# A change to a kernel

A Trainium2 kernel in Tile. Each change is traced through the code before it is run; then its result is given, and at the end why.

## The inputs

From the reference program:

~~~python
D_MODEL = 1024
BATCH = 1
SEQ = 512
DEPTH = 1
HEAD_DIM = 64
RWKV_HEADS = 8
RWKV_WIDTH = RWKV_HEADS * HEAD_DIM
ATT_Q_HEADS = 8
ATT_KV_HEADS = 2
ATT_GROUP = ATT_Q_HEADS // ATT_KV_HEADS
ATT_WIDTH = ATT_Q_HEADS * HEAD_DIM
KV_WIDTH = ATT_KV_HEADS * HEAD_DIM
WINDOW = 128
BLOCK = 128
DECAY_LORA = 32
ICLR_LORA = 32
GATE_LORA = 96
D_FF = 2816
N_BRANCH = 2
RMS_EPS = 1e-6
GN_EPS = 64e-5
RWKV_COLS = 3 * RWKV_WIDTH + DECAY_LORA + ICLR_LORA + GATE_LORA
ATT_COLS = ATT_WIDTH + 2 * KV_WIDTH
GATE_COLS = N_BRANCH * D_MODEL
IN_COLS = RWKV_COLS + ATT_COLS + GATE_COLS
kernel_name = "rwkv7_swa_sink_macaron_hybrid"
_first_inputs = setup_inputs
_narrow_inputs = setup_inputs
~~~

The reference program's inputs, by name, type and shape:

~~~text
x: float32 [1, 512, 1024]
ffn1_norm: float32 [1, 1024]
ffn1_w_gate: float32 [1, 1024, 2816]
ffn1_w_up: float32 [1, 1024, 2816]
ffn1_w_down: float32 [1, 2816, 1024]
mix_norm: float32 [1, 1024]
w_in: float32 [1, 1024, 4512]
rwkv_mu: float32 [1, 1696]
rwkv_w0: float32 [1, 512]
rwkv_w_lora_up: float32 [1, 32, 512]
rwkv_a0: float32 [1, 512]
rwkv_a_lora_up: float32 [1, 32, 512]
rwkv_g_lora_up: float32 [1, 96, 512]
rwkv_k_k: float32 [1, 512]
rwkv_k_a: float32 [1, 512]
rwkv_r_k: float32 [1, 8, 64]
rwkv_ln_w: float32 [1, 512]
rwkv_ln_b: float32 [1, 512]
attn_q_norm: float32 [1, 64]
attn_k_norm: float32 [1, 64]
attn_sinks: float32 [1, 8]
w_branch_rwkv: float32 [1, 512, 1024]
w_branch_attn: float32 [1, 512, 1024]
w_out: float32 [1, 1024, 1024]
ffn2_norm: float32 [1, 1024]
ffn2_w_gate: float32 [1, 1024, 2816]
ffn2_w_up: float32 [1, 1024, 2816]
ffn2_w_down: float32 [1, 2816, 1024]
final_norm: float32 [1, 1024]
~~~

## The kernel

This version passes the check below.

~~~python
from contextlib import ExitStack, contextmanager
import concourse.bass as bass
import concourse.tile as tile
from concourse import mybir
from concourse._compat import with_exitstack
from concourse.masks import make_identity
F32 = mybir.dt.float32
F32R = mybir.dt.float32r
U8 = mybir.dt.uint8
AF = mybir.ActivationFunctionType
ALU = mybir.AluOpType
AX = mybir.AxisListType
P = 128
T = 512
RW = 512
D = 1024
KT = D // P
DFF = 2816
FT = DFF // P
HALVES = ((0, 12), (12, 10))
HD = 64
C = 64
NCH = T // C
NB = T // P
DECAY = 0.6065306597126334
RMS_EPS = 1e-6
GN_EPS = 64e-5
NEG = -1.0e30
TINY = 1.0e-24
COL_R, COL_K, COL_V, COL_L = 0, 512, 1024, 1536
COL_Q, COL_AK, COL_AV, COL_GR, COL_GA = 1696, 2208, 2336, 2464, 3488
WU = 512
WB = {"a": (4, 4, 4), "b": (3, 3, 3)}
JOBS = ("k0 r0 v0 K V q0 k1 r1 v1 q1 g0 k2 r2 v2 g1 q2 g2 k3 r3 v3 g3 q3 "
        + " ".join([f"g{c}" for c in range(4, 16)] + [f"b{c}" for c in range(8)])).split()
STEPS = "p0 c p1 w0 a1 p2 w1 a2 p3 a3 w2 w3".split()
RATIO = 1.5
class InOrder:
    def __init__(self, tc, engine):
        self.tc, self.engine = tc, engine
    def __getattr__(self, name):
        f = getattr(self.engine, name)
        return lambda *a, **k: self.tc.keep_in_program_order(f(*a, **k))
class Interleaved:
    def __init__(self, pe, ahead):
        self.pe, self.ahead, self.credit = pe, ahead, 0.0
    def spend(self, ns):
        self.credit += RATIO * ns
        while self.credit > 0:
            self.credit -= next(self.ahead, 1e9)
    def matmul(self, out, lhsT, rhs, **k):
        self.pe.matmul(out, lhsT=lhsT, rhs=rhs, **k)
        self.spend(4 * max(_free(lhsT), _free(rhs)) / 2.4)
    def transpose(self, out, in_, ident):
        self.pe.transpose(out, in_, ident)
        self.spend(_free(in_) / 2.4)
def _free(a):
    n = 1
    for d in a.shape[1:]:
        n *= d
    return n
@with_exitstack
def hybrid_layer_kernel(
    ctx: ExitStack,
    tc: tile.TileContext,
    x, ffn1_norm, ffn1_w_gate, ffn1_w_up, ffn1_w_down, mix_norm, w_in,
    rwkv_mu, rwkv_w0, rwkv_w_lora_up, rwkv_a0, rwkv_a_lora_up, rwkv_g_lora_up,
    rwkv_k_k, rwkv_k_a, rwkv_r_k, rwkv_ln_w, rwkv_ln_b,
    attn_q_norm, attn_k_norm, attn_sinks,
    w_branch_rwkv, w_branch_attn, w_out,
    ffn2_norm, ffn2_w_gate, ffn2_w_up, ffn2_w_down, final_norm,
    out,
    dbg=None,
):
    nc = tc.nc
    v, s, g, pe, dma = nc.vector, nc.scalar, nc.gpsimd, nc.tensor, nc.sync
    ALLP = slice(0, P)
    const = ctx.enter_context(tc.tile_pool(name="const", bufs=1))
    big = ctx.enter_context(tc.tile_pool(name="big", bufs=1))
    wpool = ctx.enter_context(tc.tile_pool(name="wpool", bufs=4))
    gp = ctx.enter_context(tc.tile_pool(name="gp", bufs=1))
    dram = ctx.enter_context(tc.tile_pool(name="dram", bufs=1, space=bass.MemoryType.DRAM))
    cur = {}
    ps = ctx.enter_context(tc.tile_pool(name="ps", bufs=4, space=bass.MemoryType.PSUM))
    def debug(name, ap):
        if dbg is not None and name in dbg:
            dma.dma_start(out=dbg[name], in_=ap)
    BUFS = {"g": 10, "w": 10, "t": 4, "hl": 4, "sm": 2, "fs": 2, "pt": 2, "AR": 2, "UV": 2, "GT": 2, "X": 2, "Zq": 2, "GI": 2,
            "bv": 2, "qn": 2, "S": 3, "tb": 2, "gt": 1, "xt": 4, "P1": 1, "rq": 2, "rd": 2, "Z": 2, "YT": 2, "h": 24, "mg": 16, "o": 1}
    def slot(tag="g", shape=(P, T), dtype=F32, name=None):
        pool = gp if tag in ("g", "t", "hl", "sm", "fs", "gt") else cur["p"]
        return pool.tile(list(shape), dtype, tag=tag, name=name or tag, bufs=BUFS.get(tag, 1))
    @contextmanager
    def phase(name):
        with tc.tile_pool(name=name, bufs=1) as p_:
            cur["p"] = p_
            yield
    def psmm(st="a"):
        return ps.tile([P, T], F32, tag="mm" + st, name="mm", bufs=1)
    def pssm(st="a"):
        return ps.tile([P, T], F32, tag="sm" + st, name="sm", bufs=3)
    def load_raw(src, nk, nc_, st):
        raw = wpool.tile([P, WU], F32, tag="wr" + st, name="wr", bufs=WB[st][0])
        dma.dma_start(out=raw[:, :nk * nc_].rearrange("p (k c) -> p k c", c=nc_), in_=src)
        return raw
    def split_w(raw, nk, nc_, st):
        n = nk * nc_
        nb = WB[st]
        hi = wpool.tile([P, WU], F32R, tag="wh" + st, name="wh", bufs=nb[1])
        lo = wpool.tile([P, WU], F32R, tag="wl" + st, name="wl", bufs=nb[2])
        s.copy(out=hi[:, :n], in_=raw[:, :n])
        v.tensor_tensor(out=lo[:, :n], in0=raw[:, :n], in1=hi[:, :n].bitcast(F32), op=ALU.subtract)
        return (hi[:, :n].rearrange("p (k c) -> p k c", c=nc_),
                lo[:, :n].rearrange("p (k c) -> p k c", c=nc_))
    def load_cols(w, c0, ncols, k0=0, k1=KT, st="a", raws=None):
        r = []
        view = None if raws else w.rearrange("(k p) c -> p k c", p=P)
        step = WU // ncols
        for k in range(k0, k1, step):
            n = min(step, k1 - k)
            raw = raws.pop(0) if raws else load_raw(view[:, k:k + n, c0:c0 + ncols], n, ncols, st)
            hi, lo = split_w(raw, n, ncols, st)
            r += [(hi[:, i, :], lo[:, i, :]) for i in range(n)]
        return r
    def mm3(acc, lhs, rhs, first=True, last=True):
        n = len(lhs)
        for k in range(n):
            (ah, al), (bh, bl) = lhs[k], rhs[k]
            pe.matmul(acc, lhsT=ah, rhs=bh, start=(first and k == 0), stop=False)
            pe.matmul(acc, lhsT=ah, rhs=bl, start=False, stop=False)
            pe.matmul(acc, lhsT=al, rhs=bh, start=False, stop=(last and k == n - 1))
    def split(src, hi, lo):
        s.copy(out=hi, in_=src)
        v.tensor_tensor(out=lo, in0=src, in1=hi.bitcast(F32), op=ALU.subtract)
    ident = const.tile([P, P], F32, name="ident")
    make_identity(nc, ident)
    ones = const.tile([P, P], F32, name="ones")
    g.memset(ones, 1.0)
    bones = const.tile([P, P], F32, name="bones")
    g.memset(bones, 0.0)
    g.memset(bones[0:HD, 0:HD], 1.0)
    g.memset(bones[HD:P, HD:P], 1.0)
    eps_rms = const.tile([P, 1], F32, name="eps_rms")
    g.memset(eps_rms, RMS_EPS)
    ffn1 = phase("ffn1")
    ffn1.__enter__()
    xv = x[0].rearrange("(b p) d -> p b d", p=P)
    fn1 = slot("fn1", (P, P))
    dma.dma_start(out=fn1[0:KT, :], in_=ffn1_norm[0].rearrange("(n p) -> n p", p=P))
    xtok = []
    first = {}
    def load_x(j):
        t_ = slot("xt", (P, NB, 2 * P))
        dma.dma_start(out=t_, in_=xv[:, :, j * 2 * P:(j + 1) * 2 * P])
        xtok.append(t_)
    def load_first(which, w, u, st):
        view = w.rearrange("(k p) c -> p k c", p=P)
        first.setdefault(which, []).append(load_raw(view[:, 4 * u:4 * u + 4, 0:P], 4, P, st))
    load_x(0)
    load_first("g", ffn1_w_gate[0], 0, "a")
    load_x(1)
    load_first("u", ffn1_w_up[0], 0, "b")
    load_x(2)
    load_x(3)
    load_first("g", ffn1_w_gate[0], 1, "a")
    load_first("u", ffn1_w_up[0], 1, "b")
    vps = pssm()
    pe.transpose(vps[:, 0:KT], fn1[0:KT, :], ident[0:KT, 0:KT])
    fn1c = const.tile([P, KT], F32, name="fn1c")
    v.tensor_copy(out=fn1c, in_=vps[:, 0:KT])
    xT = [slot("g", name="xT") for k in range(KT)]
    x1d = dram.tile([D, T], F32, name="x1d")
    xh = [big.tile([P, T], F32R, name=f"xh{k}") for k in range(KT)]
    xl = [big.tile([P, T], F32R, name=f"xl{k}") for k in range(KT)]
    xhl = list(zip(xh, xl))
    rs = big.tile([P, T], F32, name="rs")
    def gain_split(k, src, gcol):
        a = s.activation(xh[k], src, AF.Copy, scale=gcol)
        return a, v.scalar_tensor_tensor(out=xl[k], in0=src, scalar=gcol, in1=xh[k].bitcast(F32),
                                         op0=ALU.mult, op1=ALU.subtract)
    ssq_acc = {}
    def ssq_add(k, src, e=None):
        sq = slot("t")
        s.activation(sq, src, AF.Square)
        if k == 0:
            ssq_acc["t"] = sq
        else:
            o = slot("t")
            e = e or (v if k in (1, 3, 5, 7) else g)
            e.tensor_tensor(out=o, in0=ssq_acc["t"], in1=sq, op=ALU.add)
            ssq_acc["t"] = o
    def newton(var, y0, o, tag="t", add=None):
        t_ = slot(tag)
        s.activation(t_, y0, AF.Square)
        if add is None:
            v.tensor_tensor(out=t_, in0=var, in1=t_, op=ALU.mult)
        else:
            v.scalar_tensor_tensor(out=t_, in0=var, scalar=add, in1=t_, op0=ALU.add, op1=ALU.mult)
        v.scalar_tensor_tensor(out=o, in0=t_, scalar=-3.0, in1=y0, op0=ALU.add, op1=ALU.mult)
    def rs_finish():
        p_ = pssm()
        pe.matmul(p_, lhsT=ones, rhs=ssq_acc["t"], start=True, stop=True)
        var = slot("t")
        s.activation(var, p_, AF.Identity, scale=1.0 / D, bias=eps_rms)
        y0 = slot("t")
        s.activation(y0, var, AF.Abs_reciprocal_sqrt)
        m_ = slot("t")
        newton(var, y0, m_)
        v.tensor_scalar(out=rs, in0=m_, scalar1=-0.5, scalar2=None, op0=ALU.mult)
    pe, v, s = (InOrder(tc, e) for e in (nc.tensor, nc.vector, nc.scalar))
    pgu = [pssm("a"), pssm("b")]
    wgu = [[], []]
    def first_split(j):
        wgu[j] += load_cols(None, 0, P, 0, 4, st="ab"[j], raws=first["gu"[j]])
    def first_mm(k):
        for j in (0, 1):
            mm3(pgu[j], wgu[j][k:k + 1], xhl[k:k + 1], first=(k == 0), last=(k + 1 == KT))
    for k in range(KT):
        p_ = psmm("ab"[k % 2])
        for b in range(NB):
            pe.transpose(p_[:, b * P:(b + 1) * P], xtok[k // 2][:, b, (k % 2) * P:(k % 2 + 1) * P], ident)
        if k % 2:
            s.copy(out=xT[k], in_=p_)
        else:
            v.tensor_copy(out=xT[k], in_=p_)
        started = gain_split(k, xT[k], fn1c[:, k:k + 1])
        if k in (0, 1, 3, 4):
            first_split(1 - k % 2 if k > 2 else k)
        if k > 1:
            first_mm(k - 2)
        if k == KT - 1:
            nextw = [load_cols(ffn1_w_gate[0], P, P), load_cols(ffn1_w_up[0], P, P, st="b")]
    for k in (KT - 2, KT - 1):
        first_mm(k)
    pe, v, s = nc.tensor, nc.vector, nc.scalar
    later = ExitStack()
    for i_ in started:
        later.enter_context(tc.issue_after(i_.ins))
    for k in range(KT):
        ssq_add(k, xT[k], v)
    rs_finish()
    cen = const.tile([P, HD], F32, name="cen")
    for h in (0, 1):
        v.tensor_scalar(out=cen[h * HD:(h + 1) * HD, :], in0=ident[h * HD:(h + 1) * HD, h * HD:(h + 1) * HD],
                        scalar1=-1.0 / HD, scalar2=None, op0=ALU.add)
    gmask = const.tile([P, 3, C], F32, name="gmask")
    g.memset(gmask, 1.0)
    for h in (0, 1):
        sl = gmask[h * HD:(h + 1) * HD]
        for a_, op_ in ((0, ALU.is_gt), (1, ALU.is_ge)):
            g.affine_select(out=sl[:, a_, :], in_=sl[:, a_, :], compare_op=op_, fill=0.0,
                            base=0, channel_multiplier=-1, pattern=[[1, C]])
    mcur = const.tile([P, P], F32, name="mcur")
    g.memset(mcur, 1.0)
    g.affine_select(out=mcur, in_=mcur, compare_op=ALU.is_ge, fill=0.0, base=0, channel_multiplier=-1,
                    pattern=[[1, P]])
    pprev = const.tile([P, P], U8, name="pprev")
    pf = slot("t")[:, 0:P]
    g.memset(pf, 1.0)
    g.affine_select(out=pf, in_=pf, compare_op=ALU.is_gt, fill=0.0, base=0, channel_multiplier=-1,
                    pattern=[[1, P]])
    v.tensor_copy(out=pprev, in_=pf)
    negs = const.tile([P, 1], F32, name="negs")
    g.memset(negs, NEG)
    smask = const.tile([P, NCH, C], F32, name="smask")
    g.memset(smask, 1.0)
    g.memset(smask[:, :, 0:1], 0.0)
    ctiny = const.tile([P, 1], F32, name="ctiny")
    g.memset(ctiny, -TINY)
    ctiny2 = const.tile([P, 1], F32, name="ctiny2")
    g.memset(ctiny2, TINY)
    eps_gn = const.tile([P, 1], F32, name="eps_gn")
    g.memset(eps_gn, GN_EPS)
    rows = {}
    vin = slot("vin", (P, P))
    g.memset(vin, 0.0)
    pos = 0
    def add_rows(name, ap, n):
        nonlocal pos
        g.dma_start(out=vin[pos:pos + n, 0:ap.shape[-1]], in_=ap)
        rows[name] = pos
        pos += n
    add_rows("mix_norm", mix_norm[0].rearrange("(n p) -> n p", p=P), 8)
    add_rows("ffn2_norm", ffn2_norm[0].rearrange("(n p) -> n p", p=P), 8)
    add_rows("mu", rwkv_mu[0, 0:1664].rearrange("(n p) -> n p", p=P), 13)
    add_rows("mug", rwkv_mu[:, 1600:1696], 1)
    for nm, ap in (("w0", rwkv_w0), ("a0", rwkv_a0), ("k_k", rwkv_k_k), ("k_a", rwkv_k_a),
                   ("ln_w", rwkv_ln_w), ("ln_b", rwkv_ln_b)):
        add_rows(nm, ap[0].rearrange("(n p) -> n p", p=P), 4)
    add_rows("r_k", rwkv_r_k[0].rearrange("(n h) d -> n (h d)", h=2), 4)
    for nm, ap in (("qn", attn_q_norm), ("kn", attn_k_norm)):
        g.dma_start(out=vin[pos:pos + 1, 0:HD], in_=ap)
        g.dma_start(out=vin[pos:pos + 1, HD:P], in_=ap)
        rows[nm] = pos
        pos += 1
    NV = pos
    def ffn_h(wg, wu, f0, nf, ahead=None):
        hh = []
        for f in range(f0, f0 + nf):
            pw = ahead.pop(0) if ahead else None
            if not pw:
                pw = [load_cols(wg, f * P, P), load_cols(wu, f * P, P, st="b")]
            if isinstance(pw[0], list):
                w, pw = pw, [pssm(), pssm("b")]
                for j in (0, 1):
                    mm3(pw[j], w[j], xhl)
            pg, pu = pw
            sg = slot("t")
            v.tensor_tensor(out=sg, in0=pg, in1=rs, op=ALU.mult)
            s.activation(sg, sg, AF.Silu)
            v.tensor_tensor(out=sg, in0=sg, in1=pu, op=ALU.mult)
            h_ = slot("h", dtype=F32R)
            l_ = slot("h", dtype=F32R)
            split(sg, h_, l_)
            hh.append((h_, l_))
        return hh
    rsh = slot("rsh")
    v.tensor_scalar(out=rsh, in0=rs, scalar1=0.5, scalar2=None, op0=ALU.mult)
    for hi_, (f0, nf) in enumerate(HALVES):
        hh = ffn_h(ffn1_w_gate[0], ffn1_w_up[0], f0, nf, [pgu, nextw] if hi_ == 0 else None)
        if hi_ == 0:
            later.close()
            vps = pssm()
            pe.transpose(vps[:, 0:P], vin, ident)
            vec = const.tile([P, NV], F32, name="vec")
            v.tensor_copy(out=vec, in_=vps[:, 0:NV])
            def col(name, i=0):
                return vec[:, rows[name] + i:rows[name] + i + 1]
            mu0 = rows["mu"]
            omu = const.tile([P, 14], F32, name="omu")
            v.tensor_scalar(out=omu, in0=vec[:, mu0:mu0 + 14], scalar1=-1.0, scalar2=1.0, op0=ALU.mult, op1=ALU.add)
            hkk = const.tile([P, 4], F32, name="hkk")
            v.tensor_scalar(out=hkk, in0=vec[:, rows["k_k"]:rows["k_k"] + 4], scalar1=0.5, scalar2=None, op0=ALU.mult)
            omka = const.tile([P, 4], F32, name="omka")
            v.tensor_scalar(out=omka, in0=vec[:, rows["k_a"]:rows["k_a"] + 4], scalar1=-1.0, scalar2=1.0,
                            op0=ALU.mult, op1=ALU.add)
            hlnw = const.tile([P, 4], F32, name="hlnw")
            v.tensor_scalar(out=hlnw, in0=vec[:, rows["ln_w"]:rows["ln_w"] + 4], scalar1=-0.5, scalar2=None, op0=ALU.mult)
            qkg = const.tile([P, 2], F32, name="qkg")
            v.tensor_tensor(out=qkg[:, 0:1], in0=col("qn"), in1=col("kn"), op=ALU.mult)
            v.tensor_scalar(out=qkg[:, 1:2], in0=qkg[:, 0:1], scalar1=-0.5 * HD ** -0.5, scalar2=None, op0=ALU.mult)
            sink = const.tile([P, 8], F32, name="sink")
            g.dma_start(out=sink, in_=attn_sinks.partition_broadcast(P) if len(attn_sinks.shape) == 1
                        else attn_sinks[0].partition_broadcast(P))
        for k in range(KT):
            pd = psmm("ab"[k % 2])
            mm3(pd, load_cols(ffn1_w_down[0], k * P, P, f0, f0 + nf, st="ab"[k % 2]), hh)
            t_ = slot("t")
            v.tensor_tensor(out=t_, in0=pd, in1=rsh, op=ALU.mult)
            v.tensor_tensor(out=xT[k], in0=xT[k], in1=t_, op=ALU.add)
            if hi_ == 1:
                gain_split(k, xT[k], col("mix_norm", k))
                ssq_add(k, xT[k])
                dma.dma_start(out=x1d[k * P:(k + 1) * P, :], in_=xT[k])
                debug(f"x1_{k}", xT[k])
    ffn1.__exit__(None, None, None)
    rs_finish()
    win = w_in[0]
    def evac_shift(p_, mi, o, n=P):
        pt = slot("pt", (P, T + 4))
        g.memset(pt[:, 0:1], 0.0)
        v.tensor_tensor(out=pt[:n, 1:T + 1], in0=p_[:n], in1=rs[:n], op=ALU.mult)
        s.activation(o[:n], pt[:n, 1:T + 1], AF.Copy, scale=omu[:n, mi:mi + 1])
        v.scalar_tensor_tensor(out=o[:n], in0=pt[:n, 0:T], scalar=vec[:n, mu0 + mi:mu0 + mi + 1],
                               in1=o[:n], op0=ALU.mult, op1=ALU.add)
        return o
    mix1 = phase("mix1")
    mix1.__enter__()
    rsc = slot("rsc", (P, 2, NB))
    prs = pssm("b")
    for b in range(NB):
        pe.transpose(prs[:, b * P:(b + 1) * P], rs[:, b * P:(b + 1) * P], ident)
    prv = prs.rearrange("p (b c) -> p b c", c=P)[:, :, 0]
    v.tensor_copy(out=rsc[:, 0, :], in_=prv)
    s.activation(rsc[:, 1, :], prv, AF.Square, scale=HD ** -0.5)
    lor = slot("GT", (P, 4, T), name="lor")
    wlo, glo, l0, l1 = (lor[:, a, :] for a in range(4))
    s.dma_start(out=wlo[0:32, :], in_=rwkv_w_lora_up[0])
    s.dma_start(out=wlo[32:64, :], in_=rwkv_a_lora_up[0])
    s.dma_start(out=glo[0:96, :], in_=rwkv_g_lora_up[0])
    lod = dram.tile([3, RW, T], F32, name="lod")
    lw = load_cols(win, COL_L, 192)
    p0 = pssm()
    mm3(p0, [(a[:, 0:P], b[:, 0:P]) for a, b in lw], xhl)
    evac_shift(p0, 12, l0, HD)
    p1 = pssm("b")
    mm3(p1, [(a[:, HD:HD + P], b[:, HD:HD + P]) for a, b in lw], xhl)
    evac_shift(p1, 13, l1, 96)
    s.activation(l0[0:32], l0[0:32], AF.Tanh)
    s.activation(l1[0:96], l1[0:96], AF.Sigmoid)
    gd = dram.tile([2 * D, T], F32, name="gd")
    COLS = {"k": COL_K, "r": COL_R, "v": COL_V, "q": COL_Q, "K": COL_AK, "V": COL_AV, "g": COL_GR, "b": 0}
    SHIFT = {"k": 4, "r": 0, "v": 8}
    done = {}
    def finish(what, p_):
        c, i = what[0], int(what[1:] or 0)
        if c == "b":
            t_ = slot("g")
            dma.dma_start(out=t_, in_=gd[(KT + i) * P:(KT + i + 1) * P, :])
            s.activation(t_, t_, AF.Sigmoid)
            v.tensor_tensor(out=t_, in0=t_, in1=p_, op=ALU.mult)
            m2s.append(t_)
            return
        if c in SHIFT:
            o = evac_shift(p_, SHIFT[c] + i, slot("g"))
        elif c == "q":
            o = slot("w", name="qn")
            s.copy(out=o, in_=p_)
        else:
            o = slot("gt" if c == "g" else "w")
            v.tensor_tensor(out=o, in0=p_, in1=rs, op=ALU.mult)
            if c == "g":
                dma.dma_start(out=gd[i * P:(i + 1) * P, :], in_=o)
        done[what] = o
    yas = []
    m2s = []
    def dense_stream():
        units = [(j, u) for j in range(len(JOBS)) for u in ((0,) if JOBS[j][0] == "b" else (0, 1))]
        ws = []
        for n, (j, u) in enumerate(units):
            while len(ws) <= min(n + 2, len(units) - 1):
                j2, u2 = units[len(ws)]
                c, i = JOBS[j2][0], int(JOBS[j2][1:] or 0)
                ws.append(load_cols(w_branch_attn[0] if c == "b" else win, COLS[c] + i * P, P, 4 * u2, 4 * u2 + 4,
                                    st="ab"[j2 % 2]))
            c = JOBS[j][0]
            if u == 0:
                p_ = psmm("ab"[j % 2])
            if c == "b" and not yas:
                load_yas()
            last = u == (0 if c == "b" else 1)
            for k in range(4):
                mm3(p_, ws[n][k:k + 1], (yas if c == "b" else xhl)[4 * u + k:4 * u + k + 1], first=(u + k == 0),
                    last=(last and k == 3))
                yield 640.0
            if last:
                finish(JOBS[j], p_)
                yield 0.0
    def load_yas():
        for i in range(4):
            o = slot("t")
            dma.dma_start(out=o, in_=yd_[(4 + i) * P:(5 + i) * P, :])
            h_, l_ = (slot("w", dtype=F32R, name="yas") for _ in (0, 1))
            split(o, h_, l_)
            yas.append((h_, l_))
    dense = dense_stream()
    sp = Interleaved(pe, dense)
    def need(what):
        while what not in done:
            next(dense)
        return done.pop(what)
    st = [None] * 4
    for i in range(4):
        cs = slice(i * P, (i + 1) * P)
        for kind, (w_, l_, k0, k1) in enumerate(((wlo, l0, 0, 32), (wlo, l0, 32, 64), (glo, l1, 0, 96))):
            pz = pssm()
            sp.matmul(pz, lhsT=w_[k0:k1, cs], rhs=l_[k0:k1], start=True, stop=True)
            o = slot("g")
            if kind == 2:
                s.copy(out=o, in_=pz)
            else:
                s.activation(o, pz, AF.Sigmoid, bias=col(("w0", "a0")[kind], i))
            dma.dma_start(out=lod[kind, cs, :], in_=o)
    P1s = [slot("P1", (P, NCH, C))]
    for a_ in P1s:
        g.memset(a_, 0.0)
    def lod_load(kind, i):
        o = slot("g")
        dma.dma_start(out=o, in_=lod[kind, i * P:(i + 1) * P, :])
        return o
    yd_ = dram.tile([D, T], F32, name="yd_")
    def prep(i, km, rm, vm):
        sg = lod_load(0, i)
        av = lod_load(1, i)
        AR = slot("AR", (P, NCH, 2, C))
        c3 = lambda ap: ap.rearrange("p (n c) -> p n c", c=C)
        sc = slot("g")
        v.tensor_tensor_scan(out=sc, data0=smask.rearrange("p n c -> p (n c)"), data1=sg, initial=0.0,
                             op0=ALU.mult, op1=ALU.add)
        eM = slot("hl", (P, NCH))
        s.activation(eM, c3(sc)[:, :, 31], AF.Exp, scale=-DECAY)
        dc = slot("g")
        v.tensor_tensor(out=c3(dc), in0=c3(sc), in1=c3(sc)[:, :, 31:32].broadcast_to([P, NCH, C]),
                        op=ALU.subtract)
        v.tensor_tensor(out=sg, in0=dc, in1=sg, op=ALU.subtract)
        E1, E2, E3 = sg, sc, dc
        s.activation(E1, sg, AF.Exp, scale=-DECAY)
        s.activation(E2, dc, AF.Exp, scale=-DECAY)
        s.activation(E3, dc, AF.Exp, scale=DECAY)
        q = slot("hl", (P, NCH), name="qn")
        v.tensor_tensor(out=q[:, 0:NCH - 1], in0=eM[:, 1:NCH], in1=c3(E2)[:, 0:NCH - 1, C - 1], op=ALU.mult)
        sq = slot("t")
        s.activation(sq, km, AF.Square, scale=col("k_k", i))
        pss = pssm()
        sp.matmul(pss, lhsT=bones, rhs=sq, start=True, stop=True)
        var = slot("t")
        s.activation(var, pss, AF.Relu, bias=ctiny)
        y0 = slot("t")
        s.activation(y0, var, AF.Abs_reciprocal_sqrt, bias=ctiny2)
        m_ = slot("t")
        newton(var, y0, m_, add=TINY)
        nkk = slot("t")
        v.scalar_tensor_tensor(out=nkk, in0=km, scalar=hkk[:, i:i + 1], in1=m_, op0=ALU.mult, op1=ALU.mult)
        v.tensor_tensor(out=AR[:, :, 0, :], in0=c3(nkk), in1=c3(E1), op=ALU.mult)
        BK = slot("BK", (P, NCH, 3, C))
        v.scalar_tensor_tensor(out=nkk, in0=nkk, scalar=-1.0, in1=av, op0=ALU.mult, op1=ALU.mult)
        v.tensor_tensor(out=BK[:, :, 1, :], in0=c3(nkk), in1=c3(E3), op=ALU.mult)
        s.activation(av, av, AF.Identity, scale=col("k_a", i), bias=omka[:, i:i + 1])
        v.tensor_tensor(out=km, in0=km, in1=av, op=ALU.mult)
        v.tensor_tensor(out=BK[:, :, 0, :], in0=c3(km), in1=c3(E3), op=ALU.mult)
        s.copy(out=BK[:, :, 2, :], in_=BK[:, :, 0, :])
        v.tensor_tensor(out=AR[:, :, 1, :], in0=c3(rm), in1=c3(E2), op=ALU.mult)
        v.scalar_tensor_tensor(out=rm, in0=rm, scalar=col("r_k", i), in1=km, op0=ALU.mult, op1=ALU.mult)
        pb = pssm()
        sp.matmul(pb, lhsT=bones, rhs=rm, start=True, stop=True)
        bv = slot("bv")
        v.tensor_tensor(out=bv, in0=pb, in1=vm, op=ALU.mult)
        GT = slot("GT", (P, NCH, 2, 192))
        gm = gmask.rearrange("p a c -> p (a c)").unsqueeze(1).broadcast_to([P, 2, 192])
        for n in range(0, NCH, 2):
            for h, lo_ in ((0, 1), (1, 0)):
                hs = slice(h * HD, (h + 1) * HD)
                pg = pssm()[:, 0:384].rearrange("p (m c) -> p m c", m=2)
                for m in (0, 1):
                    bk = BK[hs, n + m, lo_:lo_ + 2, :]
                    sp.matmul(pg[:, m, 0:2 * C], lhsT=bk, rhs=AR[hs, n + m, :, :], start=True, stop=True)
                    sp.transpose(pg[:, m, 2 * C:3 * C], bk.rearrange("p a c -> p (a c)"), ident[hs, hs])
                v.tensor_tensor(out=GT[:, n:n + 2, h, :], in0=pg, in1=gm, op=ALU.mult)
        pvv = pssm()
        for n in range(NCH):
            ns = slice(n * C, (n + 1) * C)
            sp.matmul(pvv[HD:P, ns], lhsT=vm[0:HD, ns], rhs=cen[0:HD, :], start=True, stop=True)
            sp.matmul(pvv[0:HD, ns], lhsT=vm[HD:P, ns], rhs=cen[HD:P, :], start=True, stop=True)
        UV = slot("UV", (P, NCH, 2, C))
        s.copy(out=UV[HD:P, :, 0, :], in_=c3(pvv)[HD:P])
        v.tensor_copy(out=UV[0:HD, :, 1, :], in_=c3(pvv)[0:HD])
        return dict(AR=AR, GT=GT, UV=UV, q=q, bv=bv)
    def blocks(t, b, i, j):
        base = t[:, i * b:(i + 1) * b, j * b:(j + 1) * b]
        ap = [list(q_) for q_ in base.ap]
        return bass.AP(tensor=base.tensor, offset=base.offset, ap=[ap[0], [2 * b * 17, 8 // b], ap[1], ap[2]])
    def bmm(o, a_, b_, pr, n, b):
        pv_ = pr[:, 0:n * b ** 3].rearrange("p (m s c u) -> p m s c u", m=n, s=b, c=b)
        sh = [HD, b, b, b]
        for m in range(n):
            v.tensor_tensor(out=pv_[:, m], in0=a_[:, m].unsqueeze(2).broadcast_to(sh),
                            in1=b_[:, m].rearrange("p u c -> p c u").unsqueeze(1).broadcast_to(sh), op=ALU.mult)
        v.tensor_reduce(out=o, in_=pv_, axis=AX.X, op=ALU.add)
    def solve(st):
        GT = st["GT"]
        GI = slot("GI", (P, NCH, C))
        g.memset(GI, 0.0)
        U = slot("U", (HD, 16, 16))
        Y = slot("Y", (HD, 16, 16))
        Yf = Y.rearrange("p s u -> p (s u)")
        Uf = U.rearrange("p s u -> p (s u)")
        g.memset(Y, 0.0)
        g.memset(Yf[:, 0:256:17], 1.0)
        ud = dram.tile([2, HD, NCH, HD], F32, name="ud", bufs=2)
        yd = dram.tile([HD, 16, 16], F32, name="yd", bufs=2)
        for h in (0, 1):
            dma.dma_start(out=ud[h], in_=GT[h * HD:(h + 1) * HD, :, h, 0:HD])
        bl = [(h, d) for h in (0, 1) for d in range(4)]
        for h, d in bl:
            p0 = h * 32 + d * 8
            dma.dma_start(out=U[p0:p0 + 8],
                          in_=ud[h, d * 16:(d + 1) * 16, :, d * 16:(d + 1) * 16].rearrange("s n u -> n s u"))
        v.tensor_copy(out=Yf[:, 1:256:34], in_=Uf[:, 1:256:34])
        for b in (2, 4, 8):
            pr = slot("pr", (HD, 512))
            V = slot("V", (HD, 64))[:, 0:8 * b].rearrange("p (m s c) -> p m s c", s=b, c=b)
            bmm(V, blocks(Y, b, 0, 0), blocks(U, b, 0, 1), pr, 8 // b, b)
            bmm(blocks(Y, b, 0, 1), V, blocks(Y, b, 1, 1), pr, 8 // b, b)
        dma.dma_start(out=yd, in_=Y)
        for h, d in bl:
            p0 = h * 32 + d * 8
            r0 = h * HD + d * 16
            dma.dma_start(out=GI[r0:r0 + 16, :, d * 16:(d + 1) * 16], in_=yd[p0:p0 + 8].rearrange("n s c -> s n c"))
        st["GI"] = GI
    def wkv(i, st):
        AR, GT, UV, GI, q = st["AR"], st["GT"], st["UV"], st["GI"], st["q"]
        HS = (slice(0, HD), slice(HD, P))
        OS = (slice(HD, P), slice(0, HD))
        YT = slot("YT", (P, NCH, C))
        v.transpose(YT, GI)
        half = lambda t, j: t.rearrange("p n (d e c) -> p n d e c", d=2, e=2)[:, :, :, j, :]
        YTh, GIh, P1 = half(YT, 0), half(GI, 1), P1s[0]
        p1 = pssm()[:, 0:256].rearrange("p (n d c) -> p n d c", d=2, c=16)
        for n in range(NCH):
            for h in (0, 1):
                sp.matmul(p1[HS[h], n], lhsT=GT[HS[h], n, h, 0:C], rhs=YTh[HS[h], n], start=True, stop=True)
        P1h = half(P1, 0)
        for d in (0, 1):
            s.copy(out=P1h[:, :, d, :], in_=p1[:, :, d, :])
        p2 = pssm()[:, 0:256].rearrange("p (n d c) -> p n d c", d=2, c=16)
        for n in range(NCH):
            for h in (0, 1):
                sp.matmul(p2[HS[h], n], lhsT=P1[HS[h], n, :], rhs=GIh[HS[h], n], start=True, stop=True)
        v.tensor_tensor(out=GIh, in0=p2, in1=GIh, op=ALU.add)
        Y1T = slot("YT")
        Y1Tv = Y1T[:, 0:256].rearrange("p (n c) -> p n c", c=32)
        v.transpose(Y1Tv[0:32], GI[0:32, :, 0:32])
        v.transpose(Y1Tv[64:96], GI[64:96, :, 0:32])
        p1 = pssm()
        for n in range(NCH):
            for h in (0, 1):
                r0 = h * HD
                sp.matmul(p1[r0:r0 + HD, n * 32:(n + 1) * 32], lhsT=GT[r0:r0 + 32, n, h, 0:64],
                          rhs=Y1Tv[r0:r0 + 32, n, :], start=True, stop=True)
        P1 = slot("YT")
        s.copy(out=P1[:, 0:256], in_=p1[:, 0:256])
        p2 = pssm()
        for n in range(NCH):
            for h in (0, 1):
                r0 = h * HD
                sp.matmul(p2[r0:r0 + 32, n * 32:(n + 1) * 32], lhsT=P1[r0 + 32:r0 + HD, n * 32:(n + 1) * 32],
                          rhs=GI[r0 + 32:r0 + HD, n, 32:64], start=True, stop=True)
        p2v = p2[:, 0:256].rearrange("p (n c) -> p n c", c=32)
        v.tensor_copy(out=GI[0:32, :, 32:64], in_=p2v[0:32])
        s.copy(out=GI[64:96, :, 32:64], in_=p2v[64:96])
        for h in (0, 1):
            g.tensor_copy(out=GT[HS[h], :, h, 0:C], in_=AR[HS[h], :, 0, :])
        py = pssm()
        for n in range(NCH):
            ns = slice(n * C, (n + 1) * C)
            last = n == NCH - 1
            pc = pssm()
            px, pu, pz = (pc[:, j * C:(j + 1) * C] for j in range(3))
            for h in (0, 1):
                ks_ = slice(0, P) if n else OS[h]
                sp.matmul(px[HS[h]], lhsT=GT[ks_, n, h, 0:C], rhs=UV[ks_, n, h, :], start=True, stop=True)
            X = slot("X", (P, C))
            s.copy(out=X, in_=px)
            if n > 0:
                if not last:
                    Zq = slot("Zq", (P, C))
                    for h in (0, 1):
                        g.tensor_scalar(out=Zq[HS[h]], in0=UV[HS[h], n, h, :], scalar1=q[HS[h], n:n + 1], scalar2=None,
                                        op0=ALU.mult)
                for h in (0, 1):
                    sp.matmul(py[HS[h], ns], lhsT=UV[HS[h], n, h, :], rhs=AR[HS[h], n, 1, :], start=True, stop=False)
            for h in (0, 1):
                sp.matmul(pu[HS[h]], lhsT=GI[HS[h], n, :], rhs=X[HS[h]], start=True, stop=True)
            v.tensor_copy(out=UV[HS[0], n, 0, :], in_=pu[HS[0]])
            s.copy(out=UV[HS[1], n, 1, :], in_=pu[HS[1]])
            if not last:
                for h in (0, 1):
                    sp.matmul(pz[HS[h]], lhsT=GT[:, n, h, 2 * C:3 * C], rhs=UV[:, n, h, :], start=True, stop=True)
                for h in (0, 1):
                    if n == 0:
                        v.tensor_scalar(out=UV[HS[h], 1, h, :], in0=pz[HS[h]], scalar1=q[HS[h], 0:1], scalar2=None,
                                        op0=ALU.mult)
                    else:
                        v.scalar_tensor_tensor(out=UV[HS[h], n + 1, h, :], in0=pz[HS[h]], scalar=q[HS[h], n:n + 1],
                                               in1=Zq[HS[h]], op0=ALU.mult, op1=ALU.add)
            for h in (0, 1):
                sp.matmul(py[HS[h], ns], lhsT=UV[:, n, h, :], rhs=GT[:, n, h, C:2 * C], start=(n == 0), stop=True)
        gl = lod_load(2, i)
        ysb = slot("o")
        s.copy(out=ysb, in_=py)
        sq = slot("t")
        s.activation(sq, py, AF.Square)
        pv_ = pssm()
        sp.matmul(pv_, lhsT=bones, rhs=sq, start=True, stop=True)
        var = slot("t")
        s.activation(var, pv_, AF.Identity, scale=1.0 / HD, bias=eps_gn)
        y0 = slot("t")
        s.activation(y0, var, AF.Abs_reciprocal_sqrt)
        m_ = slot("t")
        newton(var, y0, m_)
        v.tensor_tensor(out=ysb, in0=ysb, in1=m_, op=ALU.mult)
        v.tensor_scalar(out=ysb, in0=ysb, scalar1=hlnw[:, i:i + 1], scalar2=col("ln_b", i),
                        op0=ALU.mult, op1=ALU.add)
        v.tensor_tensor(out=ysb, in0=ysb, in1=st["bv"], op=ALU.add)
        v.tensor_tensor(out=ysb, in0=ysb, in1=gl, op=ALU.mult)
        debug(f"yr{i}", ysb)
        if i < 3:
            dma.dma_start(out=yd_[i * P:(i + 1) * P, :], in_=ysb)
        return ysb
    def qk_norm(x_, gcol, o):
        sq = slot("w", name="tb")
        s.activation(sq, x_, AF.Square)
        pss = pssm("b")
        sp.matmul(pss, lhsT=bones, rhs=sq, start=True, stop=True)
        var = slot("w", name="tb")
        s.activation(var, pss, AF.Identity, scale=1.0 / HD, bias=eps_rms)
        y0 = slot("w", name="tb")
        s.activation(y0, var, AF.Abs_reciprocal_sqrt)
        newton(var, y0, y0, "w")
        v.scalar_tensor_tensor(out=o, in0=x_, scalar=gcol, in1=y0, op0=ALU.mult, op1=ALU.mult)
    def att_kv(kraw, vT):
        kn = kraw
        qk_norm(kraw, qkg[:, 1:2], kn)
        ks = slot("w", name="ks")
        for h in (0, 1):
            dma.dma_start(out=ks[h * HD:(h + 1) * HD, :], in_=kn[(1 - h) * HD:(2 - h) * HD, :])
        pvt = pssm("b")
        for b in range(NB):
            sp.transpose(pvt[:, b * P:(b + 1) * P], vT[:, b * P:(b + 1) * P], ident)
        vtok = slot("w", name="vtok")
        s.copy(out=vtok, in_=pvt)
        vtv = vtok.rearrange("p (b c) -> p b c", c=P)
        return (kn, ks), vtv
    def att_q(qr):
        sq = slot("w", name="tb")
        s.activation(sq, qr, AF.Square)
        pq = pssm("b")[:, 0:2 * NB].rearrange("p (b h) -> p b h", h=2)
        for b in range(NB):
            sp.matmul(pq[:, b, :], lhsT=sq[:, b * P:(b + 1) * P], rhs=bones[:, 0:P:HD], start=True, stop=True)
        rq = slot("rq", (P, 4, NB, 2))
        var, y0, t0, o = (rq[:, j] for j in range(4))
        v.tensor_tensor(out=var, in0=pq, in1=rsc[:, 1, :].unsqueeze(2).broadcast_to([P, NB, 2]), op=ALU.mult)
        v.tensor_scalar(out=var, in0=var, scalar1=RMS_EPS, scalar2=None, op0=ALU.add)
        s.activation(y0, var, AF.Abs_reciprocal_sqrt)
        v.tensor_tensor(out=t0, in0=y0, in1=y0, op=ALU.mult)
        v.tensor_tensor(out=t0, in0=t0, in1=var, op=ALU.mult)
        v.tensor_scalar(out=t0, in0=t0, scalar1=-0.5, scalar2=1.5, op0=ALU.mult, op1=ALU.add)
        v.tensor_tensor(out=o, in0=t0, in1=y0, op=ALU.mult)
        v.tensor_tensor(out=o, in0=o, in1=rsc[:, 0, :].unsqueeze(2).broadcast_to([P, NB, 2]), op=ALU.mult)
        return qr, o
    def att(i, q_, kd, vtv):
        qn, rq = q_
        kv = i // 2
        po = pssm("b")
        for h in (0, 1):
            hq = 2 * i + h
            hs = slice(h * HD, (h + 1) * HD)
            S = slot("w", name="S")
            Sv = S.rearrange("p (b c) -> p b c", c=P)
            for b2 in (0, 1):
                pS = pssm("b")
                pSv = pS.rearrange("p (b a c) -> p b a c", b=2, a=2)
                for bb in (0, 1):
                    b = 2 * b2 + bb
                    qs = qn[hs, b * P:(b + 1) * P]
                    if b == 0:
                        sp.matmul(pSv[:, 0, 1, :], lhsT=qs, rhs=kd[(kv + h) % 2][hs, 0:P], start=True, stop=True)
                    else:
                        sp.matmul(pSv[:, bb, :, :], lhsT=qs, rhs=kd[(kv + h) % 2][hs, (b - 1) * P:(b + 1) * P],
                                  start=True, stop=True)
                s.copy(out=Sv[:, 2 * b2:2 * b2 + 2, :], in_=pSv[:, :, 1, :])
                for bb in (0, 1):
                    b = 2 * b2 + bb
                    v.copy_predicated(out=Sv[:, b, :], mask=pprev, data=negs.broadcast_to([P, P]) if b == 0 else pSv[:, bb, 0, :])
            sm = slot("sm", (P, 4, 8))
            mx, nm, es, dn = (sm[:, a, 0:4] for a in range(4))
            v.tensor_reduce(out=mx, in_=Sv, axis=AX.X, op=ALU.max)
            v.tensor_tensor(out=mx, in0=mx, in1=rq[:, :, h], op=ALU.mult)
            v.tensor_scalar(out=nm, in0=mx, scalar1=sink[:, hq:hq + 1], scalar2=-1.0, op0=ALU.max, op1=ALU.mult)
            for b in range(NB):
                s.activation(Sv[:, b, :], Sv[:, b, :], AF.Exp, scale=rq[:, b, h:h + 1], bias=nm[:, b:b + 1],
                             accum_out=dn[:, b:b + 1])
            s.activation(es, nm, AF.Exp, bias=sink[:, hq:hq + 1])
            v.tensor_tensor(out=dn, in0=dn, in1=es, op=ALU.add)
            v.reciprocal(out=dn, in_=dn)
            v.tensor_tensor(out=Sv, in0=Sv, in1=dn.unsqueeze(2).broadcast_to([P, NB, P]), op=ALU.mult)
            pT = pssm("b")
            for b in range(NB):
                sp.transpose(pT[:, b * P:(b + 1) * P], Sv[:, b, :], ident)
            pTv = pT.rearrange("p (b c) -> p b c", c=P)
            Pc, Pp = slot("w", name="Pc"), slot("w", name="Pp")
            v.tensor_tensor(out=Pc.rearrange("p (b c) -> p b c", c=P), in0=pTv,
                            in1=mcur.unsqueeze(1).broadcast_to([P, NB, P]), op=ALU.mult)
            v.tensor_tensor(out=Pp[:, 0:3 * P], in0=pT[:, P:4 * P], in1=Pc[:, P:4 * P], op=ALU.subtract)
            for b in range(NB):
                bs = slice(b * P, (b + 1) * P)
                sp.matmul(po[hs, bs], lhsT=vtv[:, b, kv * HD:(kv + 1) * HD], rhs=Pc[:, bs],
                          start=True, stop=(b == 0))
                if b > 0:
                    sp.matmul(po[hs, bs], lhsT=vtv[:, b - 1, kv * HD:(kv + 1) * HD], rhs=Pp[:, (b - 1) * P:b * P],
                              start=False, stop=True)
        o = slot("w", name="ya")
        s.copy(out=o, in_=po)
        dma.dma_start(out=yd_[(4 + i) * P:(5 + i) * P, :], in_=o)
        debug(f"ya{i}", o)
    for what in STEPS:
        i = int(what[1:] or 0)
        if what[0] == "p":
            st[i] = prep(i, *(need(c + str(i)) for c in "krv"))
            solve(st[i])
        elif what[0] == "w":
            y3 = wkv(i, st[i])
        else:
            if what == "c":
                kvs = att_kv(need("K"), need("V"))
            att(i, att_q(need(f"q{i}")), *kvs)
    for _ in dense:
        pass
    for i in range(4):
        o = y3
        if i < 3:
            o = slot("t")
            dma.dma_start(out=o, in_=yd_[i * P:(i + 1) * P, :])
        split(o, xh[i], xl[i])
    mix1.__exit__(None, None, None)
    with phase("mix2"):
        mg = []
        for k in range(KT):
            m1 = slot("g")
            dma.dma_start(out=m1, in_=gd[k * P:(k + 1) * P, :])
            s.activation(m1, m1, AF.Sigmoid)
            sx = "ab"[k % 2]
            pr_ = psmm(sx)
            mm3(pr_, load_cols(w_branch_rwkv[0], k * P, P, 0, 4, st=sx), xhl[0:4])
            v.tensor_tensor(out=m1, in0=m1, in1=pr_, op=ALU.mult)
            v.tensor_tensor(out=m1, in0=m1, in1=m2s[k], op=ALU.add)
            h_ = slot("mg", dtype=F32R)
            l_ = slot("mg", dtype=F32R)
            split(m1, h_, l_)
            mg.append((h_, l_))
        acc = [[slot("g", name="acc") for _ in (0, 1)] for b in range(NB)]
        for k in range(KT):
            p_ = psmm("ab"[k % 2])
            mm3(p_, load_cols(w_out[0], k * P, P, st="ab"[k % 2]), mg)
            xk = slot("t")
            dma.dma_start(out=xk, in_=x1d[k * P:(k + 1) * P, :])
            v.tensor_tensor(out=xk, in0=xk, in1=p_, op=ALU.add)
            debug(f"x2_{k}", xk)
            gain_split(k, xk, col("ffn2_norm", k))
            ssq_add(k, xk)
            pt_ = pssm()
            for b in range(NB):
                pe.transpose(pt_[:, b * P:(b + 1) * P], xk[:, b * P:(b + 1) * P], ident)
            for b in range(NB):
                s.copy(out=acc[b][k // 4][:, (k % 4) * P:(k % 4 + 1) * P], in_=pt_[:, b * P:(b + 1) * P])
    rs_finish()
    prc = pssm()
    for b in range(NB):
        pe.transpose(prc[:, b * P:(b + 1) * P], rs[:, b * P:(b + 1) * P], ident)
    rcol = const.tile([P, NB], F32, name="rcol")
    v.tensor_scalar(out=rcol, in0=prc.rearrange("p (b c) -> p b c", c=P)[:, :, 0], scalar1=0.5, scalar2=None,
                    op0=ALU.mult)
    ffn2 = phase("ffn2")
    ffn2.__enter__()
    fnb = slot("fnb", (P, D))
    s.dma_start(out=fnb, in_=final_norm[0].partition_broadcast(P))
    fs = const.tile([P, NB, 8], F32, name="fs")
    ov = out[0].rearrange("(b p) d -> p b d", p=P)
    for hi_, (f0, nf) in enumerate(HALVES):
        hh = ffn_h(ffn2_w_gate[0], ffn2_w_up[0], f0, nf)
        for dh in (0, 1):
            wd = []
            for f in range(nf):
                wd += load_cols(ffn2_w_down[0], dh * 512, 512, f0 + f, f0 + f + 1, st="ab"[f % 2])
            pds = ([psmm(), psmm("b"), pssm(), pssm("b")] if dh == 0
                   else [pssm(), pssm("b"), pssm(), pssm("b")])
            end = hi_ == 1 and dh == 1
            nt = 6 if end else 0
            def down(f, b):
                bs = slice(b * P, (b + 1) * P)
                mm3(pds[b], [(a[:, bs], c[:, bs]) for a, c in hh[f:f + 1]], wd[f:f + 1],
                    first=(f == 0), last=(f + 1 == nf))
            for f in range(nf - nt):
                for b in range(NB):
                    down(f, b)
            for b in range(NB):
                for f in range(nf - nt, nf):
                    down(f, b)
                a_ = acc[b][dh]
                v.scalar_tensor_tensor(out=a_, in0=pds[b], scalar=rcol[:, b:b + 1], in1=a_, op0=ALU.mult, op1=ALU.add)
                if hi_ == 1 and dh == 0:
                    j_ = slot("t")
                    s.activation(j_, a_, AF.Square, scale=1.0 / 32, accum_out=fs[:, b, 0:1])
                    v.tensor_scalar(out=fs[:, b, 1:2], in0=fs[:, b, 0:1], scalar1=RMS_EPS, scalar2=None, op0=ALU.add)
                    v.tensor_tensor(out=a_, in0=a_, in1=fnb[:, 0:512], op=ALU.mult)
                if end:
                    m0, m1, y0, va, t0, t1, r_ = (fs[:, b, j:j + 1] for j in range(1, 8))
                    j_ = slot("t")
                    s.activation(j_, a_, AF.Square, scale=1.0 / 32, accum_out=m1)
                    s.activation(y0, m1, AF.Abs_reciprocal_sqrt, bias=m0)
                    v.tensor_tensor(out=va, in0=m1, in1=m0, op=ALU.add)
                    v.tensor_scalar(out=t0, in0=y0, scalar1=y0, scalar2=va, op0=ALU.mult, op1=ALU.mult)
                    v.tensor_scalar(out=t1, in0=t0, scalar1=-0.5, scalar2=1.5, op0=ALU.mult, op1=ALU.add)
                    v.tensor_tensor(out=r_, in0=t1, in1=y0, op=ALU.mult)
                    s.activation(acc[b][0], acc[b][0], AF.Copy, scale=r_)
                    s.dma_start(out=ov[:, b, 0:512], in_=acc[b][0])
                    v.scalar_tensor_tensor(out=a_, in0=a_, scalar=r_, in1=fnb[:, 512:1024], op0=ALU.mult, op1=ALU.mult)
                    dma.dma_start(out=ov[:, b, 512:1024], in_=a_)
    ffn2.__exit__(None, None, None)
_INS = ["x", "ffn1_norm", "ffn1_w_gate", "ffn1_w_up", "ffn1_w_down", "mix_norm", "w_in", "rwkv_mu", "rwkv_w0",
        "rwkv_w_lora_up", "rwkv_a0", "rwkv_a_lora_up", "rwkv_g_lora_up", "rwkv_k_k", "rwkv_k_a", "rwkv_r_k",
        "rwkv_ln_w", "rwkv_ln_b", "attn_q_norm", "attn_k_norm", "attn_sinks", "w_branch_rwkv", "w_branch_attn",
        "w_out", "ffn2_norm", "ffn2_w_gate", "ffn2_w_up", "ffn2_w_down", "final_norm"]
_OUTS = [((1, 512, 1024), "float32")]
def kernel(**inputs):
    import numpy as _np
    import concourse.bacc as _bacc
    import concourse.tile as _tile
    from concourse import mybir as _mybir
    from concourse.bass_utils import run_bass_kernel_spmd as _run
    nc = _bacc.Bacc("TRN2", target_bir_lowering=False, num_devices=1)
    arrays, args = {}, []
    for name in _INS:
        a = _np.ascontiguousarray(inputs[name])
        arrays[f"in_{name}_dram"] = a
        args.append(nc.dram_tensor(f"in_{name}_dram", a.shape, _mybir.dt.from_np(a.dtype), kind="ExternalInput").ap())
    for i, (shape, dtype) in enumerate(_OUTS):
        dt = _mybir.dt.from_np(_np.dtype(dtype))
        args.append(nc.dram_tensor(f"out_{i}_dram", shape, dt, kind="ExternalOutput").ap())
    with _tile.TileContext(nc) as tc:
        hybrid_layer_kernel(tc, *args)
    r = _run(nc, [arrays], core_ids=[0])
    got = tuple(r.results[0][f"out_{i}_dram"] for i in range(len(_OUTS)))
    return got[0]
~~~

## The check

Each version is built for the chip and then run in the instruction-level simulator with its race detector on. The run must end, and the outputs must be finite and agree with the reference within bounds. A version can fail by a data race, a semaphore race, a deadlock, NaN or inf, wrong values, a read of memory that it has not written, or a refusal by the build. The simulator fills memory that was never written with NaN and refuses most reads of bytes that still belong to an earlier tile. Tile gives a tile its slot at its first write; tiles of one tag take their slots in the order in which the code first writes them, while other ready work may be reordered; a deadlock over slots is found when the kernel is built.

## Change 1, to the kernel above

~~~diff
--- before.py
+++ after.py
@@ -34,7 +34,7 @@
 JOBS = ("k0 r0 v0 K V q0 k1 r1 v1 q1 g0 k2 r2 v2 g1 q2 g2 k3 r3 v3 g3 q3 "
         + " ".join([f"g{c}" for c in range(4, 16)] + [f"b{c}" for c in range(8)])).split()
 STEPS = "p0 c p1 w0 a1 p2 w1 a2 p3 a3 w2 w3".split()
-RATIO = 1.5
+RATIO = 1.4
 class InOrder:
     def __init__(self, tc, engine):
         self.tc, self.engine = tc, engine
@@ -47,7 +47,8 @@
     def spend(self, ns):
         self.credit += RATIO * ns
         while self.credit > 0:
-            self.credit -= next(self.ahead, 1e9)
+            d = next(self.ahead, 1e9)
+            self.credit = self.credit - d if d < 1e9 else 0.0
     def matmul(self, out, lhsT, rhs, **k):
         self.pe.matmul(out, lhsT=lhsT, rhs=rhs, **k)
         self.spend(4 * max(_free(lhsT), _free(rhs)) / 2.4)
@@ -414,6 +415,7 @@
         done[what] = o
     yas = []
     m2s = []
+    atts_done = []
     def dense_stream():
         units = [(j, u) for j in range(len(JOBS)) for u in ((0,) if JOBS[j][0] == "b" else (0, 1))]
         ws = []
@@ -427,6 +429,8 @@
             if u == 0:
                 p_ = psmm("ab"[j % 2])
             if c == "b" and not yas:
+                while not atts_done:
+                    yield 1e9
                 load_yas()
             last = u == (0 if c == "b" else 1)
             for k in range(4):
@@ -784,6 +788,8 @@
             if what == "c":
                 kvs = att_kv(need("K"), need("V"))
             att(i, att_q(need(f"q{i}")), *kvs)
+            if i == 3:
+                atts_done.append(True)
     for _ in dense:
         pass
     for i in range(4):
~~~

### Trace

1. The diff, hunk by hunk.
- `RATIO` 1.5 to 1.4: dense work traced per `sp` instruction; changes the trace order of tags g, w, t, gt, pt, wr/wh/wl, PSUM mma, mmb.
- `spend`: a value of 1e9 now zeroes `credit`.
- `atts_done = []`: a Python list.
- `dense_stream`: yields 1e9 before `load_yas()` until `atts_done` is filled; touches the reads of `yd_` rows 512:1024 and the open tile `p_` (tag mma, b0 is job 34).
- Step loop: fills `atts_done` after `att(3)`.

2. Does `spend` end? On 1e9 the credit becomes 0.0 and `while self.credit > 0` exits. After exhaustion every call does one `next` that returns the default and resets.

3. Can `need` spin on the 1e9 yield? It asks only for k, r, v, K, V, q, jobs 0 to 21; all are in `done` before b0 is reached. `for _ in dense` runs after a3, the tenth of twelve steps, when the list is non-empty.

4. Are the `yd_` rows written before `load_yas` reads them? `att(i)` writes rows (4+i)*128 onward; step c runs `att(0)`, then a1, a2, a3. The gate places the reads after all four writes. `yd_` is a pool tile, so Tile tracks the order.

5. Does the gate fire? Jobs 0 to 33 yield 8 × 640 = 5120 each, 174,080 in total, which at 1.4 needs 124,300 ns of spend. Costs: a matmul is 1.667 × max free, a transpose free/2.4.
- LoRA loop: 12 × 853 = 10,240.
- prep: 1707 + 16×213 + 16×53 + 16×107 = 7680.
- att_kv: 853 + 213 = 1067.
- att_q plus att: 853 + 2×(213 + 3×427 + 213 + 7×213) = 7253.
- wkv: 3×16×107 + 16×53 + 76×107 + 853 = 14,933.

Cumulative: LoRA 10,240; p0 17,920; c 26,240; p1 33,920; w0 48,853; a1 56,107; p2 63,787; w1 78,720; a2 85,973; p3 93,653; a3 100,907; w2 115,840; w3 130,773.

6. Position in jobs is spend × RATIO / 5120, plus work forced by `need`, which takes no credit.
- After LoRA: 2.8 jobs at 1.4, 3.0 at 1.5. `need("v0")` forces to 3.0, about +0.2.
- After p0: 5.1, K and V done. att_kv brings 5.4; `need("q0")` forces to 6.0, in both versions.
- After att0: 8.0 (old 8.1); `need("v1")` forces 9.0 in both.
- From 9.0 at 26,240, new: p1 11.1, w0 15.2, a1 17.2, p2 19.3, w1 23.4, a2 25.3, p3 27.4, a3 29.4, w2 33.5, b0 reached early in w3.
- Old: 11.25, 15.6, 17.75, 20.0, 24.4, 26.5, 28.75, 30.9, w2 35.25.
All later needs are already met. b0 is reached after a3, so the gate never blocks. All b jobs total 8 × 2560 = 4 units; w3 adds 4.1, reaching 37.6 of 38, and the drain loop traces the rest.

7. Tag g, 10 slots: can a first write wait on a release that lies behind it?
- In p0 the live tiles are k0, r0, v0, sg, av, sc, dc: 7; jobs 3 to 5 use tag w.
- In p1: k1, r1, v1 plus 4, and job 11 (k2) just starts: 7.
- In p2: 3 + 4, with k3 and r3 finishing at 18 and 19: at most 9 new. Old reached 20.0, perhaps 10 with v3. km, rm, vm have their last reads inside prep.
- After p2: k3, r3, v3, then gl in w1: 4. In p3: 7.
- In w3: `m2s` reaches up to 7 before `gl = lod_load(2, i)`, fewer than old's 8; 8 live at most.
- mix2: 8 `m2s` plus m1 as unchanged code; m1 is freed by its split.
The new peak is 9.

8. Tag w, 10 slots: kn, ks, vtok stay until a3; queued q tiles: q1 from 10, q2 from 16, q3 from 22. In a1: 3 + q1 + q2 + S, Pc, Pp, ya = 9. In a2: q2, q3, again 9. `yas` takes 8 in w3, after the a3 readers: 8.

9. Tag t, 4 slots: `load_yas` now lands in w3's early matmuls, where wkv holds no t tile; each o is freed by its split. Tag o: `y3` is written at the end of w3 and read by the final split only.

10. PSUM groups: dense accumulates in its own tiles mma and mmb, each padded to a bank, so its `start=True` clears no bits of `py` or `po`. The gd rows 8+i read by b jobs are written by g8 to g15, jobs 26 to 33, earlier in the stream.

11. Weighing. No operand, shape or pool size changes; only trace order moves, by up to two jobs later. The riskiest access is `load_yas` reading `yd_`, closed by `while not atts_done` and by the count in step 6. The remaining risk is a slot deadlock, not supported by the counts in steps 7 to 9. The version is expected to pass.

Verdict before the run: it passes the check (chance of passing: 88 in 100).

### Result

The version passed the check.

## Why change 1 passed

A near version produced NaN or inf:

~~~text
NonfiniteError: yd__3383 has 65536 nan elements, 100%
~~~

From that version to this one:

~~~diff
--- before.py
+++ after.py
@@ -35,5 +35,5 @@
         + " ".join([f"g{c}" for c in range(4, 16)] + [f"b{c}" for c in range(8)])).split()
 STEPS = "p0 c p1 w0 a1 p2 w1 a2 p3 a3 w2 w3".split()
-RATIO = 1.8
+RATIO = 1.4
 class InOrder:
     def __init__(self, tc, engine):
@@ -48,5 +48,6 @@
         self.credit += RATIO * ns
         while self.credit > 0:
-            self.credit -= next(self.ahead, 1e9)
+            d = next(self.ahead, 1e9)
+            self.credit = self.credit - d if d < 1e9 else 0.0
     def matmul(self, out, lhsT, rhs, **k):
         self.pe.matmul(out, lhsT=lhsT, rhs=rhs, **k)
@@ -415,4 +416,5 @@
     yas = []
     m2s = []
+    atts_done = []
     def dense_stream():
         units = [(j, u) for j in range(len(JOBS)) for u in ((0,) if JOBS[j][0] == "b" else (0, 1))]
@@ -428,4 +430,6 @@
                 p_ = psmm("ab"[j % 2])
             if c == "b" and not yas:
+                while not atts_done:
+                    yield 1e9
                 load_yas()
             last = u == (0 if c == "b" else 1)
@@ -785,4 +789,6 @@
                 kvs = att_kv(need("K"), need("V"))
             att(i, att_q(need(f"q{i}")), *kvs)
+            if i == 3:
+                atts_done.append(True)
     for _ in dense:
         pass
~~~

The weak point is `load_yas()`, which reads `yd_[(4 + i) * P:(5 + i) * P, :]` whenever the dense stream reaches b0, job 34. The last of those blocks is written only at the end of step a3. The rule comes from the code and the check's description: a read traced before its write is not ordered after that write, and unwritten memory holds NaN in the simulator.

At `RATIO = 1.8`, 34 × 5120 = 174,080 of dense work needs 96,711 ns of spend. That falls inside a3, which spans 93,653 to 100,907. The message counts 65536 NaN elements at 100%, one 128 × 512 block, and by this count rows 896:1024 are the only block read by `load_yas()` whose store, at the end of `att(3)`, had not yet been traced.

At `RATIO = 1.4` the stream stands at 29.4 jobs after a3 and reaches b0 early in w3, so the ratio alone keeps the order. In the original kernel, 1.5 gave 30.9 after a3 and protected the same lines.

`while not atts_done: yield 1e9` enforces the order whatever the ratio, and the reset in `spend` lets the stream resume afterwards. The gate does not block at 1.4; the gate at 1.8 is not run, and neither is the chip.

The trace in hindsight. Step 5's 124,300 ns is too high: it leaves out the 14 yields of 640 that `need` forces without credit, and with them b0 is reached at about 117,900 ns, still in w3. Steps 4 to 6 decided it: step 4 placed the `yd_` reads after all four `att` stores, and steps 5 and 6 put b0 in w3, with a3 ending at 29.4 jobs; the costs and positions recount as written. Step 7's "up to 7" `m2s` tiles before `gl` is an upper bound; the count there is 6. Step 4 rested on Tile tracking a DRAM pool tile, which held in this run. The result settles step 11's open doubt: the build found no slot deadlock. It does not exercise the 1e9 yield, since the gate never blocks at 1.4.

To carry over. When a pacing constant such as `RATIO` changes how a generator's work is interleaved at trace time, add up the credit to find where each read of another step's output is traced. Then check that the write, or a gate like `atts_done`, comes before it.
